# A change to a kernel

A Trainium2 kernel in raw Bass. Each change is traced through the code before it is run; then its result is given, and at the end why.

## The inputs

From the reference program:

~~~python
D_MODEL = 1024
BATCH = 1
SEQ = 256
DEPTH = 4
N_MIXERS = 3
PLE_DIM = 256
D_FF = 2816
EPS = 1e-6
HG_HEADS = 8
HG_DK = D_MODEL // HG_HEADS
HG_DV = D_MODEL // HG_HEADS
HG_CHUNK = 64
ML_HEADS = 4
ML_DQK = D_MODEL // 2 // ML_HEADS
ML_DV = D_MODEL // ML_HEADS
ML_CHUNK = 64
ML_GATE_CAP = 15.0
SW_HEADS = 16
SW_KV_HEADS = 4
SW_GROUP = SW_HEADS // SW_KV_HEADS
SW_HD = 64
WINDOW = 128
SW_BLOCK = 128
N_A = (DEPTH + 2) // 3
N_B = (DEPTH + 1) // 3
N_C = DEPTH // 3
DEPTH_2 = 1
HEAD_DIM = 64
BRANCH_WIDTH = D_MODEL // 2
A_GROUPS = ((128, 1), (512, 4), (2048, 16))
A_HEADS = BRANCH_WIDTH // HEAD_DIM
B_HEADS = BRANCH_WIDTH // HEAD_DIM
B_KV_HEADS = B_HEADS // 4
M_HEADS = 4
M_HEAD_DIM = BRANCH_WIDTH // M_HEADS
N_MEM = 256
GRID_W = 64
ROPE_THETA = 10000.0
Q_BLOCK = 128
NORM_EPS = 1e-6
NEG_INF = -1e30
N_BRANCHES = 3
A_QKV = 3 * len(A_GROUPS) * A_HEADS * HEAD_DIM
B_Q = B_HEADS * HEAD_DIM
B_KV = B_KV_HEADS * HEAD_DIM
M_Q = M_HEADS * M_HEAD_DIM
def setup_inputs(seed=0):
    out = dict(first_inputs(seed))
    for name, value in second_inputs(seed + 1).items():
        if name != "x":
            out[name + "_2"] = value
    return out
def setup_inputs(seed=0):
    import zlib
    import numpy as np
    out = dict(_drawn_inputs(seed))
    spreads = {}
    factors = {'hg_g_norm': 3.362,
     'ml_norm': 6.156,
     'sw_q_norm': 8.0,
     'sw_k_norm': 8.0,
     'sw_sinks': 117.573,
     'b_merge_2': 3.172,
     'q_norm_2': 3.883,
     'k_norm_2': 14.668,
     'g_mem_2': 9.524,
     'w_br_a_2': 3.67,
     'g_post_2': 5.481}
    for name, (base, spread) in spreads.items():
        noise = np.random.default_rng([zlib.crc32(name.encode()), seed]).standard_normal(out[name].shape)
        drawn = base * np.exp(spread * noise) if base else spread * noise
        out[name] = __import__('jax').numpy.asarray(drawn.astype(out[name].dtype))
    for name, factor in factors.items():
        out[name] = (out[name] * factor).astype(out[name].dtype)
    return out
~~~

## The kernel

This version passes the check below. Parts that the changes do not touch are left out, as marked.

~~~python
from contextlib import ExitStack
import numpy as np
import concourse.bass as bass
from concourse import mybir
F32 = mybir.dt.float32
F32R = mybir.dt.float32r
U8 = mybir.dt.uint8
ALU = mybir.AluOpType
ACT = mybir.ActivationFunctionType
AX_X = mybir.AxisListType.X
P = 128
T = 256
TB = T // P
D_MODEL = 1024
KC = D_MODEL // P
# ... lines 16 to 33 left out
UNIT = 2048
RAW = 6
SPLIT = 3
# ... lines 37 to 48 left out
    done, out = {}, []
# ... lines 50 to 61 left out
def weight_units(inputs, phases):
    a = {k: np.asarray(v) for k, v in inputs.items()}
    ffn = 0
    for kind, layer in phases:
        if kind == "ffn":
            gu, down = a["w_ffn_gu"][layer, ffn % 2], a["w_ffn_down"][layer, ffn % 2]
            ffn += 1
            def up(j):
                return columns_unit(gu, np.concatenate([span(P * j, P), span(D_FF + P * j, P)]))
# ... lines 71 to 123 left out
    for half in range(2):
# ... lines 125 to 138 left out
S_GMEM = S_GPRE + KC
# ... lines 140 to 173 left out
LEVELS = (64, 32, 16, 8, 4, 2, 1)
NEG = -1e30
def constants():
    p = np.arange(P)
    ident = np.eye(P, dtype=np.float32)
    ones = np.ones((P, P), np.float32)
# ... lines 180 to 236 left out
def build(nc, phases, x_t, p_t, mem_t, weights, smalls_d, c_common, c_levels, c_swa, c_second, out):
    begin = starts(phases)
    NU = begin[-1]["units"]
    with ExitStack() as ctx:
        def sb(name, shape, dt=F32):
            return ctx.enter_context(nc.sbuf_tensor(name, shape, dt))
        def sem(name):
            return ctx.enter_context(nc.semaphore(name))
# ... lines 245 to 248 left out
        xg_hi = sb("xg_hi", [P, KC, T], F32R)
        xg_lo = sb("xg_lo", [P, KC, T], F32R)
        mo_hi = sb("mo_hi", [P, KC, T], F32R)
        mo_lo = sb("mo_lo", [P, KC, T], F32R)
        common = sb("common", [P, 1280])
        smalls = sb("smalls", [P, SMALLS])
        levels = sb("levels", [P, len(LEVELS) * P], U8)
        rstd = sb("rstd", [P, T])
        rcol = sb("rcol", [P, 4])
        tiny = sb("tiny", [P, 96])
        S = sb("scratch", [P, 7 * UNIT + UNIT // 2])
        ps = ctx.enter_context(nc.psum_tensor("ps", [P, 8, 512], F32))
        eps = sb("eps", [P, 1])
        EPSB = eps[:, 0:1]
        ident, ones, halves, causal, rot, rot32 = (common[:, i * P:(i + 1) * P] for i in range(6))
        def selector(h):
            return common[0:ML_HEADS, (6 + h) * P:(7 + h) * P]
        def gain(at, c):
            return smalls[:, at + c:at + c + 1]
        def chunks(at, n, t=T):
# ... lines 269 to 272 left out
        weights_used = sem("weights_used")
        bank_read = sem("bank_read")
        acc_ready = sem("acc_ready")
        consts_loaded = sem("consts_loaded")
        x_loaded = sem("x_loaded")
        x_updated = sem("x_updated")
        xg_ready = sem("xg_ready")
        squares_ready = sem("squares_ready")
        square_sum = sem("square_sum")
        sums_ready = sem("sums_ready")
# ... lines 283 to 288 left out
        hidden_ready = sem("hidden_ready")
        p_loaded = sem("p_loaded")
        p_hi_ready = sem("p_hi_ready")
        p_ready = sem("p_ready")
# ... lines 293 to 299 stand in the diff
        phase_consts = sem("phase_consts")
        out_ready = sem("out_ready")
        out_stored = sem("out_stored")
        nphase = len(phases)
        def at(i, what):
            return begin[i].get(what, 0)
        def rcols(i):
# ... lines 307 to 312 stand in the diff
                return S_GPRE
            place = {"hg": 1, "ml": 1, "sw": 1, "ple": 3}.get(kind)
# ... lines 315 to 318 left out
        SQ_SUM = S[:, UNIT:UNIT + T]
        FFN_T = chunks(UNIT + T, 6)
        FFN_H = chunks(UNIT + 7 * T, 2)
        PLE_P = chunks(6 * UNIT, 2)
# ... lines 323 to 325 left out
        HG_D = [S[:, (4 + i) * UNIT:(5 + i) * UNIT] for i in range(2)]
        HG_AT = S[:, 6 * UNIT:7 * UNIT].rearrange("p (g t) -> p g t", t=P)
# ... lines 328 to 334 stand in the diff
        ML_K = chunks(UNIT + 1024, 4)
        ML_V = S[:, 2 * UNIT:3 * UNIT].rearrange("p (b f) -> p b f", b=TB)
# ... lines 337 to 356 left out
        SE_MSUM, SE_RMEM = S[:, 4864:5120], S[:, 5120:5376]
        SE_MEM, SE_MSQ = chunks(4 * UNIT, KC), chunks(5 * UNIT, KC)
# ... lines 359 to 362 left out
        SE_GATE = [chunks(4 * UNIT + i * 512, 2) for i in range(2)]
        SE_MERGED, SE_Y, SE_YSQ = chunks(0, KC), chunks(2048, KC), chunks(5 * UNIT, KC)
# ... lines 365 to 370 left out
        def quad_groups(Q, K, V, kvs, window):
            out = []
            for kv in range(kvs):
                for n in range(TB):
                    k0 = P if window and n == 0 else 0
                    g = dict(slots=4, width=256, k0=k0, scale=HD ** -0.5, scores=[], values=[], kv=kv, n=n)
                    for hh in range(4):
                        r, slot = head_half(hh), (hh % 2) * 2 + hh // 2
# ... lines 379 to 412 left out
        own = []
# ... lines 414 to 441 left out
            sp.wait_ge(out_stored, 16)
# ... lines 443 to 448 stand in the diff
                if kind == "ple":
                    pool.wait_ge(x_updated, KC * i)
                    pool.dma_start(PLE_P, p_t[layer]).then_inc(p_loaded, 16)
                elif kind == "sw":
# ... lines 453 to 460 stand in the diff
            def passes(w, a, k, wc, ac, w_first):
                for wp, ap in ((w_hi, a[0]), (w_lo, a[0]), (w_hi, a[1])):
                    weight = wp[:, w, wc]
                    act = ap[:, k, ac]
# ... lines 465 to 481 stand in the diff
                pe.wait_ge(bank_read, e + 1)
                for b in range(TB):
                    for k in range(KC):
                        wc = slice(k * 256, (k + 1) * 256)
                        for j, (l, r) in enumerate(passes(n % SPLIT, a, k, wc, slice(b * P, (b + 1) * P), False)):
# ... lines 487 to 495 stand in the diff
                            last = nc.tensor.matmul(ps[:, 4 + c // 2, (c % 2) * T:(c % 2 + 1) * T], l, r,
                                                    start=(first and k == 0 and j == 0 and c % 2 == 0),
                                                    stop=(last_unit and k == 1 and j == 2), skip_group_check=True)
# ... lines 499 to 523 stand in the diff
                         chunk_sem=acc_ready if s == STEPS - 1 else None)
# ... lines 525 to 534 left out
                down(s, n0 + 3 * s + 2)
# ... lines 536 to 560 stand in the diff
                mixer_head(i)
# ... lines 562 to 603 left out
                for h in range(HG_HEADS):
# ... lines 605 to 608 left out
                    if h % 2:
                        last.then_inc(m["sums"], 1)
# ... lines 611 to 618 stand in the diff
                mixer_head(i)
# ... lines 620 to 642 left out
                for h in range(ML_HEADS):
                    pe.wait_ge(m["w"], h + 1)
                    w0, w1 = ML_W[:, h, 0:T], ML_W[:, h, T:T + P]
                    for d in range(2):
                        v = ML_V[:, :, h * ML_DV + d * P:h * ML_DV + (d + 1) * P]
                        nc.tensor.matmul(ps[:, h, d * T:(d + 1) * T], v[:, 0], w0, start=True, stop=False,
                                         skip_group_check=True)
                        last = nc.tensor.matmul(ps[:, h, d * T + P:(d + 1) * T], v[:, 1], w1, start=False, stop=True,
                                                skip_group_check=True)
# ... lines 652 to 654 left out
                    nc.tensor.matmul(o[:, P:T], ones, w1, start=False, stop=True,
                                     skip_group_check=True).then_inc(m["den"], 1)
# ... lines 657 to 662 left out
                for h in range(ML_HEADS):
# ... lines 664 to 667 left out
                    if h % 2:
                        last.then_inc(m["sums"], 1)
# ... lines 670 to 677 stand in the diff
                        return
# ... lines 679 to 705 left out
            def sw(i):
                m = own[i]
                n0, e0 = at(i, "units"), at(i, "banks")
                def sums(p):
# ... lines 710 to 720 left out
                sums(4)
                sums(5)
# ... lines 723 to 730 stand in the diff
            def second(i):
# ... lines 732 to 749 stand in the diff
                    project(n0 + u, e0 + u, XG)
                project_tokens(n0 + 9, e0 + 9, XG)
# ... lines 752 to 765 left out
                for half in range(2):
                    u0 = 10 + 9 * half
                    banks_clear(att_before(i, 2 + half))
                    def turn(p):
# ... lines 770 to 799 left out
                for u in range(4):
                    pe.wait_ge(m["low"], 4)
                    project(n + u, e + u, MO)
# ... lines 803 to 810 stand in the diff
            def high(m, dm=0, turn=0):
                if m >= NU:
                    return
                act.wait_ge(raw_full[m % RAW], 16 * turn + 16 * (m // RAW + 1))
# ... lines 815 to 825 stand in the diff
                nc.scalar.activation(rstd[:], rstd[:], ACT.Exp, scale=-0.5).then_inc(rstd_ready, 1)
            chain = [0]
            def link(ins):
                chain[0] += 1
                ins.then_inc(act_chain, 1)
# ... lines 831 to 846 stand in the diff
                        up(2 * s + 1, n0 + 3 * s, 6 * it, 4 * it, it)
                        high(n0 + 3 * s + 1 + SPLIT, 6 * it, it)
                s = STEPS - 1
                up(2 * s, n0 + 3 * s - 1)
                up(2 * s + 1, n0 + 3 * s)
                high(n0 + 3 * s + 1 + SPLIT)
# ... lines 853 to 876 stand in the diff
                m = own[i]
                n0, e0 = at(i, "units"), at(i, "banks")
# ... lines 879 to 891 stand in the diff
                                         scale=tiny[:, c:c + 1]).then_inc(m["logf"], 1)
                for u in range(4, 8):
                    act.wait_ge(bank_read, e0 + u + 5)
# ... lines 895 to 924 left out
                gates_out(i, m, n0 + 12, e0 + 12, HG_K, ACT.Silu)
# ... lines 926 to 933 stand in the diff
                        act.wait_ge(m["lin"], 1)
                        link(nc.scalar.activation(g, g, ACT.Tanh, scale=1.0 / GATE_CAP))
                        link(nc.scalar.activation(sp, f, ACT.Exp, scale=-GATE_CAP))
                        nc.scalar.activation(sp, sp, ACT.Ln, bias=ones[0:4, 0:1]).then_inc(m["soft"], 1)
# ... lines 938 to 959 left out
            def attention(g0, groups, sinks=False, from_psum=False):
# ... lines 961 to 975 left out
                for g, G in enumerate(groups):
# ... lines 977 to 985 left out
                    nc.scalar.copy(dst, src).then_inc(att["pt"], 1)
# ... lines 987 to 993 stand in the diff
                        ins = nc.scalar.activation(
# ... lines 995 to 1000 left out
                for u in range(6):
                    act.wait_ge(bank_read, e0 + u + 5)
                    if u >= 4:
# ... lines 1004 to 1010 stand in the diff
                roots(4, 6)
                attention(att_before(i), quad_groups(SW_QK, SW_QK[:, 8:12], SW_V, SW_KV, True), sinks=True)
                for u in range(4):
                    act.wait_ge(att["taken"], att_before(i) + 2 * u + 2)
                    nc.scalar.copy(mo_hi[:, 2 * u:2 * u + 2], SW_O[:, 2 * u:2 * u + 2]).then_inc(mo_high, 1)
                for u in range(4):
                    high(n0 + 7 + u + SPLIT)
# ... lines 1018 to 1030 stand in the diff
                    pair = SE_QB[:, 2 * p:2 * p + 2] if p < 2 else SE_KB
                    nc.scalar.activation(SE_SQ[:, 2 * p:2 * p + 2], pair, ACT.Square).then_inc(m["sq"], 1)
# ... lines 1033 to 1094 left out
        def _(dve):
            chain = [0]
            def link(ins):
                chain[0] += 1
                ins.then_inc(dve_chain, 1)
                dve.wait_ge(dve_chain, chain[0])
            V = nc.vector
            def low(m, dm=0):
                if m >= NU:
                    return
                dve.wait_ge(weights_hi, m + 1 + dm)
                V.tensor_tensor(w_lo[:, m % SPLIT, :], raw[:, m % RAW, :], w_hi[:, m % SPLIT, :].bitcast(F32),
                                ALU.subtract).then_inc(weights_split, 1)
            def row(v, n):
# ... lines 1109 to 1128 stand in the diff
            def scale_tokens(n, e, dst, col):
                dve.wait_ge(weights_used, n + 1)
# ... lines 1131 to 1143 stand in the diff
                    V.tensor_tensor(FFN_T[:, 4 + j % 2], pair(e)[:, 1], rstd[:], ALU.mult).then_inc(bank_read, 1)
                    dve.wait_ge(bank_read, e + 5 + dh)
# ... lines 1146 to 1158 stand in the diff
                        up(2 * s + 1, n0 + 3 * s, 6 * it, 4 * it)
                        low(n0 + 3 * s + 1 + SPLIT, 6 * it)
# ... lines 1161 to 1164 left out
                for u in range(4):
# ... lines 1166 to 1169 left out
                    two = x[:, 2 * u:2 * u + 2]
                    link(V.scalar_tensor_tensor(two, pair(4 + u, True), 0.5, two, ALU.mult, ALU.add))
                    next_operand(i, 2 * u, 2)
# ... lines 1173 to 1202 stand in the diff
                    dve.wait_ge(weights_used, unit + u + 1)
                    two = x[:, 2 * u:2 * u + 2]
                    V.tensor_tensor(two, two, pair(e + u), ALU.add).then_inc(bank_read, 1)
# ... lines 1206 to 1208 left out
            def lower_bounds(i, layer):
# ... lines 1210 to 1233 left out
                link(V.tensor_tensor(tiny[:, 8:16], tiny[:, 64:72], tiny[:, 48:56], ALU.mult))
            def hg(i):
# ... lines 1236 to 1245 stand in the diff
                    V.tensor_scalar(HG_B[:, two], HG_B[:, two], 2.0 ** -60, None, ALU.max).then_inc(m["clamp"], 1)
                    for c in (2 * u, 2 * u + 1):
# ... lines 1248 to 1254 stand in the diff
                    for g in range(4 * (u - 4), 4 * (u - 3)):
                        h, b = g // 2, slice((g % 2) * P, (g % 2 + 1) * P)
# ... lines 1257 to 1303 left out
                for p in range(4):
                    dve.wait_ge(m["rs"], p + 1)
                    for c in (2 * p, 2 * p + 1):
                        ins = V.scalar_tensor_tensor(HG_B[:, c], ps[:, c // 2, (c % 2) * T:(c % 2 + 1) * T],
# ... lines 1308 to 1312 left out
            def ml(i):
                m = own[i]
                n0, e0 = at(i, "units"), at(i, "banks")
                g = next_gain(i)
# ... lines 1317 to 1334 stand in the diff
                            link(V.tensor_tensor(R[j], ps[0:4, 4, j * T:(j + 1) * T], rstd[0:4, :], ALU.mult))
                            ins = V.tensor_scalar(R[j], R[j], smalls[0:4, S_BIF + j:S_BIF + j + 1], None, ALU.add)
# ... lines 1337 to 1369 left out
                for c in range(KC):
# ... lines 1371 to 1373 left out
                    ins = V.scalar_tensor_tensor(ML_H[:, c], ML_H[:, c], gain(S_MLN, c), ML_GUARD[:, c // 2], ALU.mult,
# ... lines 1375 to 1423 left out
            def normalise(dst, g, roots, count):
                for c in range(2):
                    ins = V.scalar_tensor_tensor(dst[:, c], dst[:, c], g, roots[:, c], ALU.mult, ALU.mult)
                ins.then_inc(count, 1)
# ... lines 1428 to 1439 stand in the diff
                              m["qk"])
# ... lines 1441 to 1450 left out
                def alibi(G, dst, src):
                    for s in range(4):
                        h = 4 * G["kv"] + (s % 2) * 2 + s // 2
                        slope = 2.0 ** (-8.0 * (h + 1) / SW_HEADS) / G["scale"]
                        ins = V.scalar_tensor_tensor(dst[:, s], SW_BIAS[:, G["k0"]:], slope, src[:, s], ALU.mult, ALU.add)
# ... lines 1456 to 1459 left out
                for u in range(4):
                    dve.wait_ge(mo_high, 4 * rcols(i) + u + 1)
                    V.tensor_tensor(mo_lo[:, 2 * u:2 * u + 2], SW_O[:, 2 * u:2 * u + 2],
                                    mo_hi[:, 2 * u:2 * u + 2].bitcast(F32), ALU.subtract).then_inc(mo_ready, 1)
                residual(i, n0 + 7, e0 + 7)
# ... lines 1465 to 1489 stand in the diff
                    scale(n0 + u, e0 + u, SE_QM[:, 2 * (u - 4):2 * (u - 4) + 2])
# ... lines 1491 to 1549 left out
                for br in range(3):
# ... lines 1551 to 1554 left out
                    for u in range(4):
                        t, two = SE_GATE[u % 2], SE_MERGED[:, 2 * u:2 * u + 2]
# ... lines 1557 to 1576 left out
                for c in range(KC):
                    ins = V.scalar_tensor_tensor(SE_Y[:, c], SE_Y[:, c], gain(S_GPOST, c), SE_YR, ALU.mult, ALU.mult)
                link(ins)
                V.tensor_tensor(x[:], x[:], SE_Y, ALU.add).then_inc(out_ready, 1)
# ... lines 1581 to 1592 stand in the diff
                link(V.memset(eps[:], EPS))
# ... lines 1594 to 1609 left out
~~~

## The check

Each version is built for the chip and then run in the instruction-level simulator with its race detector on. The run must end, and the outputs must be finite and agree with the reference within bounds. A version can fail by a data race, a semaphore race, a deadlock, NaN or inf, wrong values, a read of memory that it has not written, or a refusal by the build. The simulator fills memory that was never written with NaN and refuses most reads of bytes that still belong to an earlier tile. The race detector takes semaphore waits and drains, with what follows from them, as order. Queue order serves between TensorE's matmuls and transposes, except in the row-tile case below; on another engine it does not order a compute instruction's write after an earlier compute instruction's read, whatever the distance. It also counts as data races, when nothing orders them, two engines on one PSUM bank and 32-partition quadrant, reads included; two matmuls from different row tiles of one tiling mode into one bank and quadrant; and two Pool instructions in which different Q7 cores both read or both write the same 16 partitions, the cores being counted from each operand's start partition. A wait on an engine's compute instruction covers its earlier compute instructions. Most reads of SBUF or PSUM bytes last written under another tensor's name are refused, padding included.

## Change 1, to the kernel above

~~~diff
--- before.py
+++ after.py
@@ -293,7 +293,6 @@
         ple_gate = sem("ple_gate")
         eps_ready = sem("eps_ready")
         rcol_sums = sem("rcol_sums")
-        rcol_ready = sem("rcol_ready")
         mo_ready = sem("mo_ready")
         dve_chain = sem("dve_chain")
         act_chain = sem("act_chain")
@@ -307,6 +306,8 @@
             return sum(k not in ("ffn", "ple") for k, _ in phases[:i])
         def bank(e):
             return ps[:, e % BANKS, :]
+        def norm_bank(i):
+            return bank(at(i, "banks") + 3) if phases[i][0] == "ple" else ps[:, 7, :]
         def next_gain(i):
             kind, layer = phases[i]
             if kind == "second":
@@ -328,7 +329,7 @@
         HG_OFF = S[:, 7 * UNIT:7 * UNIT + 1024].rearrange("p (h t) -> p h t", t=P)
         HG_SQ = HG_D[0].rearrange("p (c t) -> p c t", t=T)
         HG_RS = HG_D[1].rearrange("p (c t) -> p c t", t=T)
-        LEVELS_IN = S[:, 0:len(LEVELS) * P]
+        LEVELS_IN = S[:, 6 * UNIT:6 * UNIT + len(LEVELS) * P]
         HG_FLAT_B, HG_FLAT_Q, HG_FLAT_K = (S[:, i * UNIT:(i + 1) * UNIT] for i in range(3))
         OUT = chunks(UNIT, KC)
         ML_Q = chunks(UNIT, 4)
@@ -443,6 +444,7 @@
         @block.gpsimd
         def _(pool):
             pool.dma_start(common[:], c_common).then_inc(consts_loaded, 16)
+            pool.wait_ge(x_updated, KC)
             pool.dma_start(LEVELS_IN, c_levels).then_inc(consts_loaded, 16)
             seen = 0
             for i, (kind, layer) in enumerate(phases):
@@ -453,8 +455,10 @@
                     pool.wait_ge(x_updated, KC * (i + 1))
                     pool.dma_start(SW_BIAS, c_swa).then_inc(phase_consts, 16)
                 elif kind == "second":
+                    pool.wait_ge(p_loaded, 16 * at(i, "ple"))
+                    pool.wait_ge(x_updated, KC * max(i - 1, 1))
+                    pool.dma_start(SE_MEM, mem_t).then_inc(p_loaded, 16)
                     pool.wait_ge(x_updated, KC * (i + 1))
-                    pool.dma_start(SE_MEM, mem_t).then_inc(p_loaded, 16)
                     pool.dma_start(SE_CONST, c_second).then_inc(phase_consts, 16)
         @block.tensor
         def _(pe):
@@ -465,17 +469,18 @@
                     yield (weight, act) if w_first else (act, weight)
             XG = (xg_hi, xg_lo)
             MO = (mo_hi, mo_lo)
-            def project(n, e, a, operand_ready=None, dn=0, de=0):
+            def project(n, e, a, operand_ready=None, by=1, dn=0, de=0):
                 pe.wait_ge(weights_split, n + 1 + dn)
                 pe.wait_ge(bank_read, e + 1 + de)
-                for half in range(2):
-                    for k in range(KC):
-                        if operand_ready and half == 0:
-                            pe.wait_ge(operand_ready[0], operand_ready[1] + k + 1)
+                for k in range(KC):
+                    if operand_ready:
+                        pe.wait_ge(operand_ready[0], operand_ready[1] + k // by + 1)
+                    for half in range(2):
                         wc = slice(k * 256 + half * P, k * 256 + (half + 1) * P)
                         for j, (l, r) in enumerate(passes(n % SPLIT, a, k, wc, slice(0, T), True)):
                             last = nc.tensor.matmul(bank(e)[:, half * T:(half + 1) * T], l, r,
-                                                    start=(k == 0 and j == 0), stop=(k == KC - 1 and j == 2))
+                                                    start=(k == 0 and j == 0 and half == 0),
+                                                    stop=(k == KC - 1 and j == 2), skip_group_check=True)
                 last.then_inc(weights_used, 1)
             def project_tokens(n, e, a):
                 pe.wait_ge(weights_split, n + 1)
@@ -487,9 +492,11 @@
                             last = nc.tensor.matmul(bank(e)[:, b * T:(b + 1) * T], l, r,
                                                     start=(k == 0 and j == 0), stop=(k == KC - 1 and j == 2))
                 last.then_inc(weights_used, 1)
-            def rows(n, a, slot, first, last_unit, dn=0, chunk_sem=None):
+            def rows(n, a, slot, first, last_unit, dn=0, chunk_sem=None, cleared=None):
                 pe.wait_ge(weights_split, n + 1 + dn)
                 for c in range(KC):
+                    if cleared and c % 2 == 0:
+                        pe.wait_ge(cleared[0], cleared[1] + cleared[2] * (c // 2))
                     for k in range(2):
                         wc = slice(k * D_MODEL + c * P, k * D_MODEL + (c + 1) * P)
                         for j, (l, r) in enumerate(passes(n % SPLIT, a, slot + k, wc, slice(0, T), True)):
@@ -499,25 +506,28 @@
                     if chunk_sem is not None and c in (1, 3, 5):
                         last.then_inc(chunk_sem, 1)
                 last.then_inc(weights_used, 1)
-            def norm_sums(i, e, ready=square_sum, done=sums_ready):
-                pe.wait_ge(bank_read, e + 1)
-                pe.wait_ge(ready, i + 1)
-                nc.tensor.matmul(bank(e)[:, 0:T], ones, SQ_SUM, start=True, stop=True).then_inc(done, 1)
-            def token_columns(i, e):
+            def norm_sums(i):
+                if i == 0:
+                    pe.wait_ge(consts_loaded, 16)
+                if phases[i][0] == "ple":
+                    pe.wait_ge(bank_read, at(i, "banks") + 4)
+                pe.wait_ge(square_sum, i + 1)
+                nc.tensor.matmul(norm_bank(i)[:, 0:T], ones, SQ_SUM, start=True, stop=True).then_inc(sums_ready, 1)
+            def token_columns(i):
                 pe.wait_ge(rstd_ready, i + 1)
                 for b in range(TB):
-                    last = nc.tensor.matmul(bank(e)[:, 256 + b:257 + b], rstd[0:1, b * P:(b + 1) * P],
+                    last = nc.tensor.matmul(norm_bank(i)[:, 256 + b:257 + b], rstd[0:1, b * P:(b + 1) * P],
                                             ones[0:1, 0:1], start=True, stop=True)
                 last.then_inc(rcol_sums, 1)
             def ffn(i):
                 n0, e0, h0 = at(i, "units"), at(i, "banks"), at(i, "hidden")
                 x0 = KC * i
                 project(n0, e0, XG, (xg_ready, x0))
-                norm_sums(i, e0 + 3)
                 project(n0 + 1, e0 + 1, XG)
+                norm_sums(i)
                 project(n0 + 2, e0 + 2, XG)
+                project(n0 + 3, e0 + 3, XG)
                 pe.wait_ge(rstd_ready, i + 1)
-                project(n0 + 3, e0 + 3, XG)
                 def down(s, n, dn=0, dh=0):
                     pe.wait_ge(hidden_ready, h0 + 2 * s + 2 + dh)
                     rows(n, MO, (2 * s) % 4, first=(s == 0), last_unit=(s == STEPS - 1), dn=dn,
@@ -536,25 +546,24 @@
             def ple(i):
                 n0, e0, x0 = at(i, "units"), at(i, "banks"), KC * i
                 pe.wait_ge(p_ready, at(i, "ple") + 1)
-                rows(n0, MO, 0, True, True)
+                rows(n0, MO, 4, True, True, cleared=(x_updated, x0 + 1, 2))
                 project(n0 + 1, e0, XG, (xg_ready, x0))
-                norm_sums(i, e0 + 3)
                 project(n0 + 2, e0 + 1, XG)
+                norm_sums(i)
                 project(n0 + 3, e0 + 2, XG)
                 pe.wait_ge(rstd_ready, i + 1)
                 project(n0 + 4, e0 + 3, XG)
             def mixer_head(i):
                 n0, e0 = at(i, "units"), at(i, "banks")
                 project(n0, e0, XG, (xg_ready, KC * i))
-                norm_sums(i, e0 + 3)
                 project(n0 + 1, e0 + 1, XG)
-                token_columns(i, e0 + 3)
+                norm_sums(i)
                 project(n0 + 2, e0 + 2, XG)
-                pe.wait_ge(rcol_ready, rcols(i) + 1)
+                token_columns(i)
                 project(n0 + 3, e0 + 3, XG)
-            def w_out(n, e):
+            def w_out(i, n, e):
                 for u in range(4):
-                    project(n + u, e + u, MO)
+                    project(n + u, e + u, MO, (mo_ready, 4 * rcols(i)) if u == 0 else None, by=2)
             def hg(i):
                 m = own[i]
                 n0, e0 = at(i, "units"), at(i, "banks")
@@ -611,8 +620,7 @@
                 pe.wait_ge(m["done"], 4)
                 for u in range(12, 16):
                     project(n0 + u, e0 + u, XG)
-                pe.wait_ge(mo_ready, 4 * rcols(i) + 4)
-                w_out(n0 + 16, e0 + 16)
+                w_out(i, n0 + 16, e0 + 16)
             def ml(i):
                 m = own[i]
                 n0, e0 = at(i, "units"), at(i, "banks")
@@ -670,8 +678,7 @@
                 pe.wait_ge(m["h"], ML_HEADS)
                 for u in range(8, 12):
                     project(n0 + u, e0 + u, XG)
-                pe.wait_ge(mo_ready, 4 * rcols(i) + 4)
-                w_out(n0 + 12, e0 + 12)
+                w_out(i, n0 + 12, e0 + 12)
             def attention(g0, groups):
                 def scores(g):
                     if g >= len(groups):
@@ -723,8 +730,7 @@
                 pe.wait_ge(bank_read, e0 + 7 + 4)
                 pe.wait_ge(m["qk"], 6)
                 attention(att_before(i), quad_groups(SW_QK, SW_QK[:, 8:12], SW_V, SW_KV, True))
-                pe.wait_ge(mo_ready, 4 * rcols(i) + 4)
-                w_out(n0 + 7, e0 + 7)
+                w_out(i, n0 + 7, e0 + 7)
             def banks_clear(g):
                 for what in ("exp", "pt", "taken"):
                     pe.wait_ge(att[what], g)
@@ -732,18 +738,17 @@
                 m = own[i]
                 n0, e0 = at(i, "units"), at(i, "banks")
                 project(n0, e0, MO, (m["memready"], 0))
-                norm_sums(i, e0 + 3)
-                project(n0 + 1, e0 + 1, MO)
                 pe.wait_ge(m["memsum"], 1)
                 nc.tensor.matmul(ps[:, 4, 0:T], ones, SE_MSUM, start=True, stop=True).then_inc(m["memsums"], 1)
-                token_columns(i, e0 + 3)
+                project(n0 + 1, e0 + 1, MO)
+                norm_sums(i)
                 pe.wait_ge(m["memrs"], 1)
                 for b in range(TB):
                     last = nc.tensor.matmul(ps[:, 4, T + b:T + b + 1], SE_RMEM[0:1, b * P:(b + 1) * P], ones[0:1, 0:1],
                                             start=True, stop=True)
                 last.then_inc(m["memcols"], 1)
                 project_tokens(n0 + 2, e0 + 2, MO)
-                pe.wait_ge(rcol_ready, rcols(i) + 1)
+                token_columns(i)
                 project_tokens(n0 + 3, e0 + 3, MO)
                 project(n0 + 4, e0 + 4, XG, (xg_ready, KC * i))
                 for u in range(5, 9):
@@ -803,8 +808,6 @@
                 pe.wait_ge(m["fsum"], 1)
                 nc.tensor.matmul(ps[:, 4, 0:T], ones, SE_YSUM, start=True, stop=True).then_inc(m["fin"], 1)
             for i, (kind, _) in enumerate(phases):
-                if i == 0:
-                    pe.wait_ge(consts_loaded, 32)
                 {"ffn": ffn, "ple": ple, "hg": hg, "ml": ml, "sw": sw, "second": second}[kind](i)
         @block.scalar
         def _(act):
@@ -815,11 +818,12 @@
                 if m >= SPLIT:
                     act.wait_ge(weights_used, m + 1 - SPLIT + dm)
                 nc.scalar.copy(w_hi[:, m % SPLIT, :], raw[:, m % RAW, :]).then_inc(weights_hi, 1)
-            def norm(i):
+            def norm(i, early):
                 act.wait_ge(x_updated, KC * (i + 1))
                 nc.scalar.activation(SQ, x[:], ACT.Square).then_inc(squares_ready, 1)
+                high(early)
                 act.wait_ge(sums_ready, i + 1)
-                sums = bank(at(i, "banks") + 3)[:, 0:T]
+                sums = norm_bank(i)[:, 0:T]
                 nc.scalar.activation(rstd[:], sums, ACT.Ln, bias=EPSB, scale=1.0 / D_MODEL).then_inc(act_chain, 1)
                 chain[0] += 1
                 act.wait_ge(act_chain, chain[0])
@@ -831,16 +835,20 @@
                 act.wait_ge(act_chain, chain[0])
             def ffn(i):
                 n0, h0 = at(i, "units"), at(i, "hidden")
-                norm(i)
-                def up(j, n, dn=0, dh=0, turn=0):
+                norm(i, n0 + SPLIT)
+                def up(j, n, dn=0, dh=0, turn=0, early=False):
                     act.wait_ge(up_scaled, h0 + j + 1 + dh)
                     nc.scalar.activation(FFN_T[:, 2 + j % 2], FFN_T[:, j % 2], ACT.Silu).then_inc(silu_ready, 1)
-                    high(n + SPLIT, dn, turn)
+                    if not early:
+                        high(n + SPLIT, dn, turn)
                     act.wait_ge(hidden_value, h0 + j + 1 + dh)
                     nc.scalar.copy(mo_hi[:, j % 4], FFN_H[:, j % 2]).then_inc(hidden_hi, 1)
                 for j in range(4):
-                    up(j, n0 + j)
+                    up(j, n0 + j, early=(j == 0))
                 high(n0 + 4 + SPLIT)
+                if i + 1 < nphase and phases[i + 1][0] == "ple":
+                    act.wait_ge(p_loaded, 16 * (at(i, "ple") + 1))
+                    nc.scalar.copy(mo_hi[:, 4:6], PLE_P).then_inc(p_hi_ready, 1)
                 with act.Fori(0, (STEPS - 3) // 2) as it:
                     for s in (2, 3):
                         up(2 * s, n0 + 3 * s - 1, 6 * it, 4 * it, it)
@@ -853,24 +861,28 @@
                 high(n0 + 3 * s + 2 + SPLIT)
             def ple(i):
                 n0, e0 = at(i, "units"), at(i, "banks")
-                act.wait_ge(p_loaded, 16 * (at(i, "ple") + 1))
-                act.wait_ge(weights_used, n0)
-                nc.scalar.copy(mo_hi[:, 0:2], PLE_P).then_inc(p_hi_ready, 1)
-                norm(i)
                 high(n0 + SPLIT)
+                norm(i, n0 + 1 + SPLIT)
                 for u in range(4):
                     act.wait_ge(bank_read, e0 + u + 5)
                     pair = PLE_T[:, 2 * u:2 * u + 2]
                     nc.scalar.activation(pair, pair, ACT.Sigmoid).then_inc(ple_gate, 1)
-                    high(n0 + 1 + u + SPLIT)
+                    if u:
+                        high(n0 + 1 + u + SPLIT)
+                if phases[i + 1:i + 2] == [("second", 0)]:
+                    act.wait_ge(p_loaded, 16 * (at(i, "ple") + 2))
+                    nc.scalar.activation(SE_MSQ, SE_MEM, ACT.Square).then_inc(own[i + 1]["memsq"], 1)
             def gates_out(i, m, unit, e, value, func):
                 for u in range(4):
                     act.wait_ge(bank_read, e + u + 5)
                     pair = value[:, 2 * u:2 * u + 2]
                     nc.scalar.activation(pair, pair, func).then_inc(m["gate"], 1)
-                    high(unit + u + SPLIT)
+                    if u < 3:
+                        high(unit + u + SPLIT)
                     act.wait_ge(m["prod"], u + 1)
                     nc.scalar.copy(mo_hi[:, 2 * u:2 * u + 2], OUT[:, 2 * u:2 * u + 2]).then_inc(mo_high, 1)
+                    if u == 3:
+                        high(unit + u + SPLIT)
                 for u in range(4, 8):
                     high(unit + u + SPLIT)
             def hg(i):
@@ -879,13 +891,14 @@
                 if phases[i][1] > 0:
                     act.wait_ge(m["lbdiff"], 1)
                     nc.scalar.activation(tiny[:, 16:48], tiny[:, 16:48], ACT.Exp).then_inc(m["lbexp"], 1)
-                norm(i)
+                norm(i, n0 + SPLIT)
                 for u in range(4):
                     act.wait_ge(bank_read, e0 + u + 5)
                     k, b = HG_K[:, 2 * u:2 * u + 2], HG_B[:, 2 * u:2 * u + 2]
                     nc.scalar.activation(b, k, ACT.Sigmoid)
                     nc.scalar.activation(k, k, ACT.Sigmoid, scale=-1.0).then_inc(m["sig"], 1)
-                    high(n0 + u + SPLIT)
+                    if u:
+                        high(n0 + u + SPLIT)
                 for c in range(KC):
                     act.wait_ge(m["clamp"], c // 2 + 1)
                     nc.scalar.activation(HG_B[:, c], HG_B[:, c], ACT.Ln, bias=tiny[:, 8 + c:9 + c],
@@ -926,8 +939,8 @@
             def ml(i):
                 m = own[i]
                 n0, e0 = at(i, "units"), at(i, "banks")
-                norm(i)
-                for u in range(8):
+                norm(i, n0 + SPLIT)
+                for u in range(1, 8):
                     high(n0 + u + SPLIT)
                     if u == 4:
                         g, f, sp = ML_ROWS[0:4, 0:2], ML_ROWS[0:4, 1], ML_ROWS[0:4, 2]
@@ -987,7 +1000,7 @@
             def sw(i):
                 m = own[i]
                 n0, e0 = at(i, "units"), at(i, "banks")
-                norm(i)
+                norm(i, n0 + SPLIT)
                 def roots(p0, p1):
                     for p in range(p0, p1):
                         act.wait_ge(m["sums"], p + 1)
@@ -1004,7 +1017,8 @@
                         act.wait_ge(m["qk"], u - 3)
                     nc.scalar.activation(SW_SQ[:, 2 * (u % 4):2 * (u % 4) + 2], SW_QK[:, 2 * u:2 * u + 2],
                                          ACT.Square).then_inc(m["sq"], 1)
-                    high(n0 + u + SPLIT)
+                    if u:
+                        high(n0 + u + SPLIT)
                     if u == 3:
                         roots(0, 4)
                 high(n0 + 6 + SPLIT)
@@ -1018,13 +1032,11 @@
             def second(i):
                 m = own[i]
                 n0, e0 = at(i, "units"), at(i, "banks")
-                norm(i)
-                act.wait_ge(p_loaded, 16 * (at(i, "ple") + 1))
-                nc.scalar.activation(SE_MSQ, SE_MEM, ACT.Square).then_inc(m["memsq"], 1)
                 act.wait_ge(m["memsums"], 1)
                 link(nc.scalar.activation(SE_RMEM, ps[:, 4, 0:T], ACT.Ln, bias=EPSB, scale=1.0 / D_MODEL))
                 nc.scalar.activation(SE_RMEM, SE_RMEM, ACT.Exp, scale=-0.5).then_inc(m["memrs"], 1)
-                for u in range(6):
+                norm(i, n0 + SPLIT)
+                for u in range(1, 6):
                     high(n0 + u + SPLIT)
                 for p in range(3):
                     act.wait_ge(bank_read, e0 + 6 + p + 5)
@@ -1109,20 +1121,22 @@
                 return v.unsqueeze(1).broadcast_to([P, n, T])
             def pair(e, fixed=False):
                 return (ps[:, e, :] if fixed else bank(e)).rearrange("p (c t) -> p c t", c=2)
-            def norm(i):
+            def norm(i, early):
                 dve.wait_ge(squares_ready, i + 1)
                 V.tensor_reduce(SQ_SUM, SQ.rearrange("p c t -> p t c"), AX_X, ALU.add).then_inc(square_sum, 1)
+                low(early)
                 dve.wait_ge(rstd_ready, i + 1)
             def next_operand(i, c0, n):
                 if i + 1 == nphase:
                     return
                 g = next_gain(i + 1)
-                for c in range(c0, c0 + n):
-                    V.tensor_scalar(xg_hi[:, c], x[:, c], gain(g, c), None, ALU.mult).then_inc(x_updated, 1)
-                for c in range(c0, c0 + n):
-                    dve.wait_ge(x_updated, KC * (i + 1) + c + 1)
-                    V.scalar_tensor_tensor(xg_lo[:, c], x[:, c], gain(g, c), xg_hi[:, c].bitcast(F32), ALU.mult,
-                                           ALU.subtract).then_inc(xg_ready, 1)
+                for two in range(c0, c0 + n, 2):
+                    for c in (two, two + 1):
+                        V.tensor_scalar(xg_hi[:, c], x[:, c], gain(g, c), None, ALU.mult).then_inc(x_updated, 1)
+                    for c in (two, two + 1):
+                        dve.wait_ge(x_updated, KC * (i + 1) + c + 1)
+                        V.scalar_tensor_tensor(xg_lo[:, c], x[:, c], gain(g, c), xg_hi[:, c].bitcast(F32), ALU.mult,
+                                               ALU.subtract).then_inc(xg_ready, 1)
             def scale(n, e, dst):
                 dve.wait_ge(weights_used, n + 1)
                 V.tensor_tensor(dst, pair(e), row(rstd[:], 2), ALU.mult).then_inc(bank_read, 1)
@@ -1131,13 +1145,13 @@
                 for b in range(TB):
                     ins = V.tensor_scalar(dst[:, b], pair(e)[:, b], rcol[:, col + b:col + b + 1], None, ALU.mult)
                 ins.then_inc(bank_read, 1)
-            def columns(i, e, col=0):
-                dve.wait_ge(rcol_sums, rcols(i) + 1 + (col > 0))
-                V.tensor_copy(rcol[:, col:col + 2], bank(e)[:, 256:258]).then_inc(rcol_ready, 1)
+            def columns(i):
+                dve.wait_ge(rcol_sums, rcols(i) + 1)
+                link(V.tensor_copy(rcol[:, 0:2], norm_bank(i)[:, 256:258]))
             def ffn(i):
                 n0, e0, h0 = at(i, "units"), at(i, "banks"), at(i, "hidden")
-                norm(i)
-                def up(j, n, dn=0, dh=0):
+                norm(i, n0 + SPLIT)
+                def up(j, n, dn=0, dh=0, early=False):
                     e = e0 + j
                     dve.wait_ge(weights_used, n + 1 + dn)
                     V.tensor_tensor(FFN_T[:, j % 2], pair(e)[:, 0], rstd[:], ALU.mult).then_inc(up_scaled, 1)
@@ -1146,13 +1160,20 @@
                     dve.wait_ge(silu_ready, h0 + j + 1 + dh)
                     V.tensor_tensor(FFN_H[:, j % 2], FFN_T[:, 2 + j % 2], FFN_T[:, 4 + j % 2],
                                     ALU.mult).then_inc(hidden_value, 1)
-                    low(n + SPLIT, dn)
+                    if not early:
+                        low(n + SPLIT, dn)
                     dve.wait_ge(hidden_hi, h0 + j + 1 + dh)
                     V.tensor_tensor(mo_lo[:, j % 4], FFN_H[:, j % 2], mo_hi[:, j % 4].bitcast(F32),
                                     ALU.subtract).then_inc(hidden_ready, 1)
                 for j in range(4):
-                    up(j, n0 + j)
+                    up(j, n0 + j, early=(j == 0))
                 low(n0 + 4 + SPLIT)
+                if i == 0:
+                    dve.wait_ge(consts_loaded, 32)
+                    link(V.tensor_copy(levels[:], LEVELS_IN))
+                if i + 1 < nphase and phases[i + 1][0] == "ple":
+                    dve.wait_ge(p_hi_ready, at(i, "ple") + 1)
+                    V.tensor_tensor(mo_lo[:, 4:6], PLE_P, mo_hi[:, 4:6].bitcast(F32), ALU.subtract).then_inc(p_ready, 1)
                 with dve.Fori(0, (STEPS - 3) // 2) as it:
                     for s in (2, 3):
                         up(2 * s, n0 + 3 * s - 1, 6 * it, 4 * it)
@@ -1173,30 +1194,52 @@
                 low(n0 + 3 * s + 2 + SPLIT)
             def ple(i):
                 n0, e0 = at(i, "units"), at(i, "banks")
-                dve.wait_ge(p_hi_ready, at(i, "ple") + 1)
-                V.tensor_tensor(mo_lo[:, 0:2], PLE_P, mo_hi[:, 0:2].bitcast(F32), ALU.subtract).then_inc(p_ready, 1)
-                norm(i)
                 low(n0 + SPLIT)
+                norm(i, n0 + 1 + SPLIT)
                 for u in range(4):
                     scale(n0 + 1 + u, e0 + u, PLE_T[:, 2 * u:2 * u + 2])
+                    if u == 3:
+                        next_operand(i, 0, 6)
                     dve.wait_ge(ple_gate, 4 * at(i, "ple") + u + 1)
                     two = PLE_T[:, 2 * u:2 * u + 2]
                     link(V.tensor_tensor(two, two, ps[:, 4 + u, :].rearrange("p (c t) -> p c t", c=2), ALU.mult))
                     link(V.tensor_tensor(x[:, 2 * u:2 * u + 2], x[:, 2 * u:2 * u + 2], two, ALU.add))
-                    if u < 3:
+                    if u in (1, 2):
                         low(n0 + 1 + u + SPLIT)
-                next_operand(i, 0, KC)
+                    if phases[i + 1:i + 2] == [("second", 0)]:
+                        memory_operand(i, u)
+                next_operand(i, 6, 2)
                 low(n0 + 4 + SPLIT)
+            def memory_operand(i, u):
+                ready = own[i + 1]
+                if u == 0:
+                    dve.wait_ge(p_loaded, 16 * (at(i, "ple") + 2))
+                    return
+                if u == 3:
+                    dve.wait_ge(ready["memsq"], 1)
+                    V.tensor_reduce(SE_MSUM, SE_MSQ.rearrange("p c t -> p t c"), AX_X,
+                                    ALU.add).then_inc(ready["memsum"], 1)
+                    return
+                c0 = 4 * (u - 1)
+                for c in range(c0, c0 + 4):
+                    V.tensor_scalar(mo_hi[:, c], SE_MEM[:, c], gain(S_GMEM, c), None, ALU.mult).then_inc(ready["memhi"], 1)
+                for c in range(c0, c0 + 4):
+                    dve.wait_ge(ready["memhi"], c + 1)
+                    V.scalar_tensor_tensor(mo_lo[:, c], SE_MEM[:, c], gain(S_GMEM, c), mo_hi[:, c].bitcast(F32),
+                                           ALU.mult, ALU.subtract).then_inc(ready["memready"], 1)
             def tail(i, m, unit, e, gate, value):
                 for u in range(4):
                     g, v, o = gate[:, 2 * u:2 * u + 2], value[:, 2 * u:2 * u + 2], OUT[:, 2 * u:2 * u + 2]
                     scale(unit + u, e + u, g)
                     dve.wait_ge(m["gate"], u + 1)
                     V.tensor_tensor(o, v, g, ALU.mult).then_inc(m["prod"], 1)
-                    low(unit + u + SPLIT)
+                    if u < 3:
+                        low(unit + u + SPLIT)
                     dve.wait_ge(mo_high, 4 * rcols(i) + u + 1)
                     V.tensor_tensor(mo_lo[:, 2 * u:2 * u + 2], o, mo_hi[:, 2 * u:2 * u + 2].bitcast(F32),
                                     ALU.subtract).then_inc(mo_ready, 1)
+                    if u == 3:
+                        low(unit + u + SPLIT)
                 residual(i, unit + 4, e + 4)
             def residual(i, unit, e):
                 for u in range(4):
@@ -1236,10 +1279,10 @@
                 m = own[i]
                 n0, e0 = at(i, "units"), at(i, "banks")
                 lower_bounds(i, phases[i][1])
-                norm(i)
+                norm(i, n0 + SPLIT)
                 for u in range(4):
-                    if u == 1:
-                        columns(i, e0 + 3)
+                    if u == 2:
+                        columns(i)
                     two = slice(2 * u, 2 * u + 2)
                     scale(n0 + u, e0 + u, HG_K[:, two])
                     dve.wait_ge(m["sig"], u + 1)
@@ -1248,7 +1291,8 @@
                         ins = V.tensor_scalar(HG_K[:, c], HG_K[:, c], tiny[:, c:c + 1], None, ALU.mult)
                     if u == 3:
                         ins.then_inc(m["qk"], 1)
-                    low(n0 + u + SPLIT)
+                    if u:
+                        low(n0 + u + SPLIT)
                 for u in range(4, 8):
                     scale(n0 + u, e0 + u, HG_Q[:, 2 * (u - 4):2 * (u - 4) + 2])
                     low(n0 + u + SPLIT)
@@ -1317,18 +1361,19 @@
                 V.tensor_tensor(tiny[:, 0:64].rearrange("p (k g) -> p k g", g=8),
                                 smalls[:, S_WIF:S_WIF + 64].rearrange("p (k g) -> p k g", g=8),
                                 smalls[:, g:g + KC].unsqueeze(2).broadcast_to([P, KC, 8]), ALU.mult).then_inc(m["wif"], 1)
-                norm(i)
+                norm(i, n0 + SPLIT)
                 R = [ML_ROWS[0:4, j] for j in range(8)]
                 one_row = ones[0:4, 0:1].broadcast_to([4, T])
                 for u in range(8):
-                    if u == 1:
-                        columns(i, e0 + 3)
+                    if u == 2:
+                        columns(i)
                     if u < 4:
                         dst = ML_Q if u < 2 else ML_K
                         scale(n0 + u, e0 + u, dst[:, 2 * (u % 2):2 * (u % 2) + 2])
                     else:
                         scale_tokens(n0 + u, e0 + u, ML_V[:, :, 256 * (u - 4):256 * (u - 3)], 0)
-                    low(n0 + u + SPLIT)
+                    if u:
+                        low(n0 + u + SPLIT)
                     if u == 3:
                         dve.wait_ge(m["gates"], 1)
                         for j in range(2):
@@ -1428,12 +1473,13 @@
             def sw(i):
                 m = own[i]
                 n0, e0 = at(i, "units"), at(i, "banks")
-                norm(i)
+                norm(i, n0 + SPLIT)
                 for u in range(4):
-                    if u == 1:
-                        columns(i, e0 + 3)
+                    if u == 2:
+                        columns(i)
                     scale(n0 + u, e0 + u, SW_QK[:, 2 * u:2 * u + 2])
-                    low(n0 + u + SPLIT)
+                    if u:
+                        low(n0 + u + SPLIT)
                 def roots(p):
                     dve.wait_ge(m["rs"], p + 1)
                     normalise(SW_QK[:, 2 * p:2 * p + 2], gain(S_SWN, p // 4), SW_SQ[:, 2 * (p % 4):2 * (p % 4) + 2],
@@ -1465,25 +1511,18 @@
             def second(i):
                 m = own[i]
                 n0, e0 = at(i, "units"), at(i, "banks")
-                dve.wait_ge(p_loaded, 16 * (at(i, "ple") + 1))
-                for c in range(KC):
-                    V.tensor_scalar(mo_hi[:, c], SE_MEM[:, c], gain(S_GMEM, c), None, ALU.mult).then_inc(m["memhi"], 1)
-                for c in range(KC):
-                    dve.wait_ge(m["memhi"], c + 1)
-                    V.scalar_tensor_tensor(mo_lo[:, c], SE_MEM[:, c], gain(S_GMEM, c), mo_hi[:, c].bitcast(F32),
-                                           ALU.mult, ALU.subtract).then_inc(m["memready"], 1)
-                norm(i)
-                dve.wait_ge(m["memsq"], 1)
-                V.tensor_reduce(SE_MSUM, SE_MSQ.rearrange("p c t -> p t c"), AX_X, ALU.add).then_inc(m["memsum"], 1)
+                norm(i, n0 + SPLIT)
                 dve.wait_ge(m["memrs"], 1)
                 for u in range(2):
                     dve.wait_ge(weights_used, n0 + u + 1)
                     V.tensor_tensor(SE_KM[:, 2 * u:2 * u + 2], pair(e0 + u), row(SE_RMEM, 2), ALU.mult).then_inc(bank_read, 1)
-                    low(n0 + u + SPLIT)
-                columns(i, e0 + 3)
+                    if u:
+                        low(n0 + u + SPLIT)
                 dve.wait_ge(m["memcols"], 1)
                 link(V.tensor_copy(rcol[:, 2:4], ps[:, 4, T:T + 2]))
                 for u in range(2, 4):
+                    if u == 3:
+                        columns(i)
                     scale_tokens(n0 + u, e0 + u, SE_VM[:, :, 256 * (u - 2):256 * (u - 1)], 2)
                     low(n0 + u + SPLIT)
                 for u in range(4, 6):
@@ -1581,12 +1620,10 @@
             PC = 16 * sum(k in ("sw", "second") for k, _ in phases)
             V.memset(eps[:], EPS).then_inc(eps_ready, 1)
             V.memset(rcol[:], 0.0).then_inc(bank_read, 4)
-            dve.wait_ge(consts_loaded, 32)
-            link(V.tensor_copy(levels[:], LEVELS_IN))
+            dve.wait_ge(x_loaded, 32)
+            next_operand(-1, 0, KC)
             for i in range(SPLIT):
                 low(i)
-            dve.wait_ge(x_loaded, 32)
-            next_operand(-1, 0, KC)
             for i, (kind, _) in enumerate(phases):
                 {"ffn": ffn, "ple": ple, "hg": hg, "ml": ml, "sw": sw, "second": second}[kind](i)
             if phases[-1][0] != "second":
~~~

### Trace

1. The diff, hunk by hunk.
 - Sems and layout: `rcol_ready` goes; `norm_bank(i)` is bank 7, or a ple's `at(i,"banks") + 3`; `LEVELS_IN` moves to `6 * UNIT`.
 - Pool: a wait on `x_updated` splits the two `consts_loaded` DMAs; `SE_MEM` loads earlier.
 - PE: `project` goes k-outer with one start flag; `rows` gains `cleared`; `norm_sums`/`token_columns` use `norm_bank`; `w_out` waits `mo_ready` per chunk pair; ple reads MO slots 4 and 5; the opening wait `consts_loaded, 32` becomes 16 in `norm_sums`.
 - ACT: `norm` issues an early `high`; p's high half moves into ffn; `SE_MSQ` moves into ple.
 - DVE: early `low`; chunks paired in `next_operand`; `columns` links; the levels copy moves into ffn 0; the p low half and `memory_operand` move earlier.

2. `project` start flags. At k=0, half=0, j=0 `start` clears the bits of the whole bank over all four quadrants and writes columns 0:256. Half 1 at k=0, j=0 has no start; its bits in 256:512 are clear, so it overwrites, and k=7, j=2 is still adding. The Trainium skill's PSUM page states exactly this for groups in disjoint columns. Both halves sum correctly. For `w_out`, `k // 2 + 1` runs 1,1,2,2,3,3,4,4 over `4 * rcols(i)`, and each `mo_ready` covers two chunks.

3. Bank 7 as norm bank. Could an earlier reader still be on it? The ffn residual reads `pair(4 + u, True)`, links, and then `next_operand` raises `x_updated`. ACT's `norm` waits `x_updated, KC * (i + 1)`, DVE reduces after `squares_ready`, and PE waits `square_sum`. So the u=3 read of bank 7 precedes the new matmul. In an ffn, PE waits `rstd_ready, i + 1` before any `down`, which closes the Ln read of bank 7. In a ple the accumulators own banks 4 to 7, and `norm_bank` is the projection bank, with `bank_read, e0 + 4`. Closed. The mixers' later bank-7 uses follow DVE work issued after `columns`, as far as the printed lines show.

4. ple `rows` with `cleared=(x_updated, x0 + 1, 2)`. x0 = 8i. For c=0 the wait is 8i+1, for c=2 8i+3, for c=6 8i+7. The preceding ffn at u raises counts 8i+2u+1 and 8i+2u+2 after its linked read of bank 4+u. Each bank is freed before the matching pair. Slots 4 and 5 are disjoint from ffn's `j % 4`. ACT writes them after `high(n0 + 4 + SPLIT)`, which waits `weights_used` beyond the last mixer unit; DVE writes mo_lo after `p_hi_ready`. Closed.

5. `PLE_P` is at `6 * UNIT`, and so is `LEVELS_IN`. Could they overlap in time? The p DMA for phase i waits `x_updated, KC * i`, the start of phase i−1. The levels copy is in ffn 0, so an overlap needs ple as phase 1. The weights list has two ffns per layer (`ffn % 2`), and the mixers sit between them by the 0.5 residual; the phase list itself is not printed. A ple at index 3 has a p load waiting x_updated 24, well after ffn 0's linked copy. No failure shown here.

6. The early memory load. `SE_MEM` fills 4·UNIT to 5·UNIT, after `x_updated, KC * (i-1)`, the start of the last ffn. FFN_T and FFN_H lie within UNIT to UNIT+9·256, below 4·UNIT. `pool.wait_ge(p_loaded, 16 * at(i, "ple"))` precedes the issue, so ACT's wait for 16·(n+1) on the p load cannot be met by increments of the memory load. `memory_operand` overwrites mo chunks at u=1 after `scale` waited `weights_used, n0 + 3`, beyond ple's `rows`. PLE_T's place is left out, so its overlap with `SE_MSUM` cannot be tested.

7. ple's `next_operand(i, 0, 6)` at u=3 rewrites xg chunks 0 to 5. The `scale` before it waited `weights_used, n0 + 5`, the last ple unit reading XG, and x chunks 0 to 5 were linked at u=0..2. Closed.

8. Slot rotation. Early `high(n0 + 3)` waits `weights_used, n0 + 1`, given by `project(n0)`, which precedes `norm_sums`. `project(n0 + 1)` needs split unit n0+1, already made. Early `low` needs only `weights_hi, n0 + 4`. PE then waits `square_sum`, which DVE raised before `low`. No cycle. Later units keep their order, since u=0 is skipped where `early` took it.

9. The constants. Pool now runs:
 `pool.dma_start(common[:], c_common).then_inc(consts_loaded, 16)`
 `pool.wait_ge(x_updated, KC)`
 `pool.dma_start(LEVELS_IN, c_levels).then_inc(consts_loaded, 16)`
 PE now has, for i=0, `pe.wait_ge(consts_loaded, 16)` before the matmul that reads `ones`, a slice of `common`. Can the levels' increments satisfy that wait? The count of 16 is a sum of 16 separate engine increments. The Trainium skill's DMA page says that with two DMAs in flight on one semaphore, a wait can pass before the earlier one has landed, because the later one's early completions fill the count.

10. Does `x_updated, KC` imply that `common` landed? It is raised by DVE's `next_operand(-1, 0, KC)`, whose only printed load wait is `x_loaded, 32`. Its operands are x and `smalls`, with gains from `smalls`, and `common` is nowhere in that chain. The former DVE wait `consts_loaded, 32`, which stood ahead of it, moved into ffn 0. So the second DMA may be issued while the first is in flight, for instance with common at 12 and levels adding 4.

11. Is PE's wait otherwise ordered before the levels' increments? `norm_sums(0)` follows `project(n0)`, which itself waits `xg_ready` up to 8, after `x_updated` 8. The levels DMA is therefore released before or around the PE wait. The Pool queue does not order the increments of the two loads against each other. No other printed wait covers `common` ahead of PE's read of `ones`. The old value of 32 counted both DMAs in full; 16 does not identify the first one. The question stays open against the code and becomes the finding.

12. Forecast. The weights, banks and operand hand-offs close on explicit waits. The `consts_loaded, 16` wait can be met by increments of two unordered DMAs, in the first phase and on every build. The associated data race on `ones` has the same root. A semaphore race is expected to be the report.

Verdict before the run: it fails with a semaphore race (chance of passing: 13 in 100).

### Result

The version failed with a semaphore race.

~~~text
SemaphoreRace: PE (I-269) waits for semaphore $111 consts_loaded >= 16, which can be met by Pool (I-140) (incremented it to 16) and also by Pool (I-142) (incremented it to 32): on hardware the wait may pass after either.
~~~

## Trying a fix

Steps 9 to 11 found this fault: PE (I-269) is `pe.wait_ge(consts_loaded, 16)`, Pool (I-140) loads `common`, Pool (I-142) loads `LEVELS_IN`. The second load must start only after the first landed. A wait in Pool supplies that and leaves the count of 32 meaningful.

~~~diff
--- before.py
+++ after.py
@@ -445,4 +445,5 @@
         def _(pool):
             pool.dma_start(common[:], c_common).then_inc(consts_loaded, 16)
+            pool.wait_ge(consts_loaded, 16)
             pool.wait_ge(x_updated, KC)
             pool.dma_start(LEVELS_IN, c_levels).then_inc(consts_loaded, 16)
~~~

The levels load now issues after the 16 increments that PE counts, so its own increments cannot stand in for them. DVE still waits for 32. The wait depends only on the first load, so it adds no cycle, semaphore or space. The remaining risk is a second fault in the moved memory, bank or slot hand-offs, some of which rest on unprinted lines. Chance of passing: 85 in 100.

The patched version passed the check.

The run confirms that ordering the two constant loads removes the race, and that no second fault showed in the simulator; the patched version was not run on a chip. The patch cures the fault. It gives up only the overlap of the `common` load with the `LEVELS_IN` load and the Pool loads behind it, and keeps the rest of the change. Starting the second load after the first landed is one cure, not a must: its increments would also be safe if they were ordered after PE's wait, or if they went to a semaphore of their own. The hand-offs that rest on unprinted lines passed together, and no run tested them one by one.

## Why change 1 failed

A wait for at least the count of a DMA not yet known to have landed is safe from another DMA's increment that it did not count only when that increment is ordered after the wait or after the increments counted. The increments of Pool (I-142) were ordered after neither: `pool.wait_ge(x_updated, KC)` follows DVE's `next_operand(-1, 0, KC)`, which waits neither for the `common` load nor for PE. Before the change PE and DVE both waited for the full `consts_loaded, 32`, which needs both loads.

Results on a chip could be wrong. The Trainium skill's DMA page says engines post +1 separately and that a shared semaphore's wait can pass before the earlier DMA lands, so PE could read stale `ones` (not run).

The trace in hindsight. The forecast was right, by the real cause. Steps 9, 10 and 11 decided it, and they hold. Step 3 on the mixers' later use of bank 7, step 5 on the phase order and step 6 on the place of PLE_T rested on left-out lines. The failing result alone did not settle them; the patched version, which keeps those lines and passed, settles them for the simulator only.

To carry over. When a wait for all of several DMAs on one semaphore is lowered to the first DMA's count, check that the issue of the next DMA is ordered after the first DMA's landing or after the lowered wait. A wait on another semaphore gives that order only if what raises it itself follows one of the two.
